# A change to a kernel

A Trainium2 kernel in raw Bass. Each change is traced through the code before it is run; then its result is given, and at the end why.

## The inputs

From the reference program:

~~~python
D_MODEL = 1024
BATCH = 1
SEQ = 512
DEPTH = 2
HEAD_DIM = 64
N_ATTN_HEADS = 8
ATTN_WIDTH = N_ATTN_HEADS * HEAD_DIM
DILATED_PATTERNS = ((128, 1), (512, 4), (2048, 16))
ROPE_THETA = 10000.0
NEG_INF = -1e30
N_DELTA_HEADS = 4
DELTA_DK = 128
DELTA_DV = 128
DELTA_K_WIDTH = N_DELTA_HEADS * DELTA_DK
DELTA_V_WIDTH = N_DELTA_HEADS * DELTA_DV
DELTA_CONV = 4
DELTA_CHUNK = 64
MIX_WIDTH = ATTN_WIDTH + DELTA_V_WIDTH
IN_COLS = 3 * ATTN_WIDTH + 2 * DELTA_K_WIDTH + 2 * DELTA_V_WIDTH + 2 * N_DELTA_HEADS
D_FF = 2816
FFN_CONV = 3
EPS = 1e-6
CHUNK = 64
POOL_WIDTH = D_MODEL // 2
POOL_WINDOWS = (2, 4, 8, 16)
N_POOL_GROUPS = len(POOL_WINDOWS)
POOL_GROUP = POOL_WIDTH // N_POOL_GROUPS
ATTN_WIDTH_2 = D_MODEL - POOL_WIDTH
N_HEADS = ATTN_WIDTH_2 // HEAD_DIM
ROPE_DIM = HEAD_DIM // 4
ROPE_THETA_2 = 500000.0
IDX_HEADS = 8
IDX_DIM = 64
IDX_ROPE_DIM = IDX_DIM // 4
TOPK_MAX = 256
Q_BLOCK = 64
D_FF_2 = 4 * D_MODEL
IN_WIDTH = sum(SPLITS)
def setup_inputs(seed=0):
    out = dict(first_inputs(seed))
    for name, value in second_inputs(seed + 1).items():
        if name != "x":
            out[name + "_2"] = value
    return out
def setup_inputs(seed=0):
    import zlib
    import numpy as np
    out = dict(_drawn_inputs(seed))
    spreads = {}
    factors = {'ffn_conv_b': 3.306,
     'g_pre_mix_2': 3.429,
     'pool_scale_2': 4.934,
     'g_post_mix_2': 4.716,
     'g_pre_ffn_2': 4.478,
     'g_post_ffn_2': 5.022}
    for name, (base, spread) in spreads.items():
        noise = np.random.default_rng([zlib.crc32(name.encode()), seed]).standard_normal(out[name].shape)
        drawn = base * np.exp(spread * noise) if base else spread * noise
        out[name] = __import__('jax').numpy.asarray(drawn.astype(out[name].dtype))
    for name, factor in factors.items():
        out[name] = (out[name] * factor).astype(out[name].dtype)
    return out
~~~

## The kernel

This version passes the check below. Parts that the changes do not touch are left out, as marked.

~~~python
from contextlib import ExitStack
import math
import numpy as np
import concourse.bass as bass
from concourse import mybir
F32 = mybir.dt.float32
F32R = mybir.dt.float32r
I32 = mybir.dt.int32
ALU = mybir.AluOpType
ACT = mybir.ActivationFunctionType
AX_X = mybir.AxisListType.X
P = 128
S = 512
D = 1024
KD = D // P
NT = S // P
LAYERS = 2
# ... lines 18 to 21 left out
HD = 64
HN = 4
CH = 64
# ... lines 25 to 41 left out
HALF_OF = ((28, 32), (HALF_A, HALF_B))
# ... lines 43 to 47 left out
N_PD2, N_PY2, N_ATT2, N_HID2 = 0, 4, 8, 12
PIECES = (8 + NJ, 12 + NH2)
# ... lines 50 to 52 left out
SLOTS = 2 * 4 * NT + 3
# ... lines 54 to 62 left out
        ahead = [[("scaled", t - 1, 0)], [("tile", t - 1, 0), ("gated", t - 1, 0)]] if t else [[], []]
# ... lines 64 to 93 left out
for _kind, _a, _k in ORDER:
    if _kind == "small":
        EVENT_OF["small"] = len(EVENT_OF)
    elif _kind == "pre":
        for _t in (2 * _a, 2 * _a + 1):
            EVENT_OF["pre", _t, _k] = len(EVENT_OF)
    elif _kind == "scan":
        EVENT_OF["scan", _a, _k] = len(EVENT_OF)
# ... lines 102 to 111 left out
for _u, _n in ((6, 2), (7, 3), (8, 3), (9, 3), (10, 3), (12, 2)):
    IX_AT[_u] = tuple(range(_y, _y + _n))
    _y += _n
assert _y == 16
TOP_AT, TOP_STEPS, _r, _r3 = {}, {}, 0, 0
for _u in range(10, IN2):
    _n, _n3 = 1 + (_u >= 18), int(_u >= 12)
    TOP_AT[_u] = [[(1, r), (2, r)] + [(3, q) for q in range(_r3, _r3 + _n3)][r - _r:r - _r + 1]
                  for r in range(_r, _r + _n)]
    _r += _n
    _r3 += _n3
# ... lines 123 to 135 stand in the diff
         ("cos1", S), ("sin1", S), ("count", S), ("turn1", P), ("turn2", P),
         ("upto", P), ("even", 1), ("odd", 1), ("causal", CH), ("level", 6 * CH), ("unit", CH), ("fold", 8), ("icnt", 16)]
CAT, _o = {}, 0
for _n, _w in CONST:
    CAT[_n] = (_o, _w)
# ... lines 141 to 147 left out
    at, o = {}, 0
    for n, w in table:
        at[n] = (o, w)
# ... lines 151 to 154 left out
PAR_W = -(-max(PAR1_W, PAR2_W) // 16) * 16
# ... lines 156 to 201 left out
        self.sem = ctx.enter_context(nc.semaphore(name))
        self.per, self.credit = per, credit
    def at(self, w, k):
        return self.credit + (LAYERS * self.per[0] if w.b else 0) + w.L * self.per[w.b] + k
class Where:
    def __init__(self, b, L):
        self.b, self.L = b, L
def build(nc, d):
    ctx = ExitStack()
    with ctx:
        def sb(name, shape, dt, c=ctx):
            return c.enter_context(nc.sbuf_tensor(name, shape, dt))
        def signal(name, first, second, credit=0):
            return Signal(ctx, nc, name, (first, second), credit)
        par = sb("par", [P, PAR_W], F32)
# ... lines 217 to 221 left out
        hH = sb("hH", [P, KD, S], F32R)
        hL = sb("hL", [P, KD, S], F32R)
        raw = sb("raw", [P, 2, KD * P], F32)
        wH = sb("wH", [P, 2, KD * P], F32R)
        wL = sb("wL", [P, 2, KD * P], F32R)
# ... lines 227 to 231 left out
        par_next = sb("par_next", [P, PAR_W], F32)
# ... lines 233 to 276 left out
        with ExitStack() as share:
# ... lines 278 to 287 left out
            pdH = sb("pdH", [P, 4, S], F32R, share)
            pdL = sb("pdL", [P, 4, S], F32R, share)
# ... lines 290 to 304 left out
        bank = [ctx.enter_context(nc.psum_tensor(f"bank{i}", [P, S], F32)) for i in range(8)]
        ACC = bank[0:2]
        STAT = bank[2]
        DB = bank[0:3]
        SC = bank[3:5]
        PT, OA, TRO = bank[5:8]
        OSUM, R1, WARM = bank[5], bank[6], bank[4]
        THIRD, FOURTH = bank[5], bank[7]
# ... lines 313 to 320 left out
        def prm(w, name, a, b):
            o = (PA2 if w.b else PA1)[name][0]
            return par[:, o + a:o + b]
# ... lines 324 to 331 left out
        piece_hi = signal("piece_hi", *PIECES)
        piece_lo = signal("piece_lo", *PIECES, 2)
# ... lines 334 to 345 left out
        x_ready = signal("x_ready", 2 * KD, 2 * KD, KD)
        h_high = signal("h_high", 2 * KD, 2 * KD)
        h_low = signal("h_low", 2 * KD, 2 * KD)
        acc_scaled = signal("acc_scaled", 12 + 2 * NJ, 0)
        par_loaded = signal("par_loaded", 16, 16)
        par_in = signal("par_in", 1, 1)
# ... lines 352 to 461 left out
        OUT = bank[7]
# ... lines 463 to 512 left out
        MT = (mT1, mT2)
# ... lines 514 to 516 left out
        def _(sp):
# ... lines 518 to 528 left out
            def halves(w, name, first_unit, p):
                second, j = divmod(p - HALF_OF[w.b][0], 4)
# ... lines 531 to 554 left out
            sp.wait_ge(x_ready.sem, x_ready.at(Where(1, LAYERS), 0))
            sp.dma_start(d["out"], x[:, :, :]).then_inc(stored, 16)
            sp.wait_ge(stored, 16)
            for s in range(2):
                sp.wait_ge(loaded[s].sem, loaded[s].at(Where(1, LAYERS), 16))
            sp.wait_ge(par_loaded.sem, par_loaded.at(Where(1, LAYERS), 16))
        @block.gpsimd
        def _(pool):
            for ring in (w_lo, piece_lo):
                pool.nop().then_inc(ring.sem, ring.credit)
            def w_low(w, i2, s):
                pool.wait_ge(w_hi.sem, w_hi.at(w, 2 * i2 + s + 1))
                pool.wait_ge(unit_done.sem, unit_done.at(w, 2 * i2 + s - 1))
                pool.tensor_tensor(wL[:, s, :], raw[:, s, :], wH[:, s, :].bitcast(F32),
                                   ALU.subtract).then_inc(w_lo.sem, 1)
            def next_low(w, i2, s):
                w_low(w, i2 + 1, s)
# ... lines 572 to 575 left out
            def third_low(w, half):
                pool.wait_ge(w_hi.sem, w_hi.at(w, FIRST[w.b][half] + 3))
                pool.tensor_tensor(wL[:, 1, :], raw[:, 0, :], wH[:, 1, :].bitcast(F32),
# ... lines 579 to 589 left out
                    w_low(w, p // 2, p % 2)
            def piece_low(w, n, src, dst, hi, shape=lambda ap: ap):
                pool.wait_ge(piece_hi.sem, piece_hi.at(w, n + 1))
# ... lines 593 to 606 stand in the diff
            pool.dma_start(posi, d["pos"].partition_broadcast(P)).then_inc(pos_in, 16)
            pool.dma_start(par_next[:, :], d["par"][0]).then_inc(par_loaded.sem, 16)
            w_low(Where(0, 0), 0, 0)
            second_low(Where(0, 0), 0)
            for q in range(4):
                pool.wait_ge(x_in[q], 16)
                pool.nop().then_inc(x_ready.sem, 2)
            for L in range(LAYERS):
                w = Where(0, L)
# ... lines 616 to 621 stand in the diff
                    next_low(w, u // 2, u % 2)
                def half_out(h):
                    if h % 2:
                        low_of(w, HALF_OF[0][0] + h // 2 + 2)
                for kind, a, k in ORDER:
                    if kind == "zout":
                        low_of(w, 26 + a)
                    if kind == "piece":
                        piece_low(w, N_ATT1 + a, att_piece(0, a), att_place(w, a, hL), att_place(w, a, hH), heads)
                    if kind == "gated":
                        piece_low(w, N_DN1 + a, piece[:, a % 2, :], out_place(a, hL), out_place(a, hH), heads)
# ... lines 633 to 646 left out
                def hidden_pair(i, q, units=(0, 1)):
                    for s in units:
                        next_low(w, i * 2 + q + 18, s)
                    piece_low(w, i * 2 + N_HID1 + q, piece[:, q, :], hidL1[:, bass.ds(i * 2 + q, 1), :],
                              hidH1[:, bass.ds(i * 2 + q, 1), :])
# ... lines 652 to 659 stand in the diff
                with pool.Fori(0, 11) as i:
                    for s in range(2):
                        next_low(w, 40 + i, s)
                next_low(w, 51, 0)
                second_low(next_layer(w), 0)
            for L in range(LAYERS):
                w = Where(1, L)
# ... lines 667 to 672 stand in the diff
                        low_of(w, u + 2)
                    j = turn_of(1, u)
                    if j is not None and j < N_ROT[1]:
# ... lines 676 to 680 left out
                    if 0 < u - POOL_U <= 4:
                        g = u - POOL_U - 1
                        piece_low(w, N_PD2 + g, piece[:, g % 2, :], pdL[:, g, :], pdH[:, g, :])
                    if u in (WPOOL + 1, WPOOL + 2):
                        for g in (0, 1) if u == WPOOL + 1 else (2, 3):
                            piece_low(w, N_PY2 + g, piece[:, g % 2, :], pdL[:, g, :], pdH[:, g, :])
                for n in range(SLOTS):
                    for h in HALVES_AT[n]:
                        if h % 2:
                            low_of(w, HALF_A + h // 2 + 2)
                    if n % 8 == 2 and n >= 10:
                        f = (n - 10) // 8
                        piece_low(w, N_ATT2 + f, piece[:, f % 2, :], att_place(w, f, hL), att_place(w, f, hH), heads)
# ... lines 694 to 700 left out
                for c in range(FCHUNKS):
                    with pool.Fori(1 - c, HCH // 2) as i:
                        for s in range(2):
                            next_low(w, i + 15 + 16 * c, s)
# ... lines 705 to 712 left out
        def _(act):
            for ring in (w_hi, unit_done, *acc_free, sq_used, sc_read, turn_done, ix_used):
                act.nop().then_inc(ring.sem, ring.credit)
            def w_high(w, i2, s):
                act.wait_ge(loaded[s].sem, loaded[s].at(w, 16 * (i2 + 1)))
                act.wait_ge(unit_done.sem, unit_done.at(w, 2 * i2 + s - 1))
                act.activation(wH[:, s, :], raw[:, s, :], ACT.Copy).then_inc(w_hi.sem, 1)
            def high_of(w, p):
                if w.b and p == WPOOL:
                    act.wait_ge(loaded[p % 2].sem, loaded[p % 2].at(w, 16 * (p // 2 + 1)))
                    act.activation(pwH[:, :], raw[:, p % 2, 0:S], ACT.Copy).then_inc(w_hi.sem, 1)
                else:
                    w_high(w, p // 2, p % 2)
            def next_high(w, i2, s):
                w_high(w, i2 + 1, s)
            def second_high(w, half):
                p = FIRST[w.b][half] + 1
                act.wait_ge(loaded[1].sem, loaded[1].at(w, 16 * (p // 2 + 1)))
                act.activation(second_of(w, half)[0], raw[:, 1, :], ACT.Copy).then_inc(w_hi.sem, 1)
            def third_high(w, half):
# ... lines 733 to 735 left out
                act.activation(wH[:, 1, :], raw[:, 0, :], ACT.Copy).then_inc(w_hi.sem, 1)
            def fourth_high(w, half):
                p = FIRST[w.b][half] + 3
                act.wait_ge(loaded[1].sem, loaded[1].at(w, 16 * (p // 2 + 1)))
                act.activation(fourth_of(w, half)[0], raw[:, 1, :], ACT.Copy).then_inc(w_hi.sem, 1)
            def use_table(name):
                act.preload_act_table_set(name)
            def unit_wait(w, i2, s):
                act.wait_ge(unit_done.sem, unit_done.at(w, 2 * i2 + s + 1))
            def piece_high(w, n, src, dst, shape=lambda ap: ap):
                act.wait_ge(piece_ready.sem, piece_ready.at(w, n + 1))
                act.activation(dst, shape(src), ACT.Copy).then_inc(piece_hi.sem, 1)
# ... lines 748 to 750 left out
            def output_root(w, half):
                act.wait_ge(sq_used.sem, sq_used.at(w, SQ_OUT[w.b][half] + KD))
                act.activation(root[:, 0, 0:NT], OSUM[:, 0:NT], ACT.Sqrt, bias=cst("eps"),
                               scale=1.0 / D).then_inc(out_root.sem, 1)
            def norm(w, half):
                r0 = SQ_NORM[w.b][half]
                first = w.b == 0 and type(w.L) is int and w.L == 0 and half == 0
                if not first:
                    third_high(w, half)
                if half == 0:
                    act.wait_ge(par_loaded.sem, par_loaded.at(w, 16))
                for k in range(KD):
                    act.wait_ge(x_ready.sem, x_ready.at(w, KD * (half - 1) + k + 1))
                    act.activation(hH[:, k, :], x[:, k, :], ACT.Copy,
# ... lines 765 to 770 left out
                act.activation(sq[:, 0, :], STAT[:, :], ACT.Copy).then_inc(parts_copied.sem, 1)
                act.wait_ge(norm_summed.sem, norm_summed.at(w, half + 1))
# ... lines 773 to 780 stand in the diff
                unit_wait(w, i2, s)
                act.wait_ge(turn_done.sem, turn_done.at(w, j - 1))
                src = THIRD if 2 * i2 + s == 2 else ACC[bank_i]
                act.activation(turn_src(w.b, j), src[:, :], ACT.Copy,
                               scale=scale).then_inc(acc_free[bank_i].sem, 1)
            def attention(w, n):
# ... lines 787 to 795 left out
                if 0 <= m < 32:
# ... lines 797 to 800 left out
                    act.activation(pt[m % 4][:, 0:wd], PT[:, 0:wd], ACT.Copy).then_inc(pt_copied.sem, 1)
                if n % 8 == 2 and n >= 10:
# ... lines 803 to 806 left out
                    act.activation(ao, OA[:, :], ACT.Copy).then_inc(sum_copied.sem, 1)
                if w.b and n % 8 == 2 and n >= 10:
                    f = (n - 10) // 8
                    piece_high(w, N_ATT2 + f, piece[:, f % 2, :], att_place(w, f, hH), heads)
            def first_half(w, h):
# ... lines 812 to 816 left out
                act.activation(MT[w.b][:, h, :], half_bank(w.b, h, 0)[:, :], ACT.Copy).then_inc(acc_free[bk].sem, 1)
                if h % 2:
                    high_of(w, p + 2)
            def second_halves(w):
                for h in range(KD):
# ... lines 822 to 826 left out
                    if h % 2 and h < KD - 1:
                        high_of(w, HALF_OF[w.b][1] + h // 2 + 2)
            def out_unit(w, k, s, j2, half, bank_i):
                unit_wait(w, j2, s)
                square(w, SQ_OUT[w.b][half] + k, k % 2, ACC[bank_i][:, :])
                act.activation(MT[w.b][:, k, :], ACC[bank_i][:, :], ACT.Copy)
                act.drain().then_inc(acc_free[bank_i].sem, 1)
            def gate_functions(w):
# ... lines 835 to 838 left out
                act.activation(gcol(EA, EA + 4), prm(w, "alog", 0, 4), ACT.Exp)
# ... lines 840 to 844 left out
            def rope_angles():
# ... lines 846 to 849 left out
                use_table(EXP)
            use_table(ROOT)
            act.wait_ge(const_in, 16)
            for L in range(LAYERS):
                w = Where(0, L)
                norm(w, 0)
                for u in range(24):
# ... lines 857 to 863 stand in the diff
                        if u == 6:
                            gate_functions(w)
                            use_table(EXP)
# ... lines 867 to 871 left out
                    act.activation(xconv(c), ACC[u % 2][:, :], ACT.Copy,
                                   scale=prm(w, "dconv", 4 * c + 3, 4 * c + 4)).then_inc(conv_in.sem, 1)
                    next_high(w, u // 2, u % 2)
# ... lines 875 to 883 left out
                for kind, a, k in ORDER:
                    if kind == "att":
                        attention(w, a)
                    elif kind == "zout":
                        high_of(w, 26 + a)
                    elif kind == "l2":
                        if a:
                            use_table("natural_log_exp_and_others")
# ... lines 892 to 913 left out
                    elif kind == "pre":
                        for t in (2 * a, 2 * a + 1):
# ... lines 916 to 923 left out
                            elif k == 4:
                                act.activation(xb[t][:, :, 0:CH], by_chunk(DB[e % 3]), ACT.Copy).then_inc(free.sem, 1)
                            elif k in (5, 8, 11, 14, 17):
                                act.activation(mb[t][:, :, 0:CH], by_chunk(DB[e % 3]), ACT.Copy).then_inc(free.sem, 1)
                            elif k == 21:
                                act.activation(dv[:, :, t * P:t * P + P], heads(DB[e % 3][:, :]), ACT.Copy).then_inc(free.sem, 1)
                            elif k == 22:
                                for p0, src in ((0, DB[e % 3]), (CH, SIDE[t % 2])):
                                    last = act.activation(dk[:, :, t * P + p0:t * P + p0 + CH], by_chunk(src), ACT.Copy)
# ... lines 933 to 942 left out
                    elif kind == "gated":
                        piece_high(w, N_DN1 + a, piece[:, a % 2, :], out_place(a, hH), heads)
                use_table(ROOT)
# ... lines 946 to 948 left out
                def hidden_pair(i, q, banks=ACC, units=((0, 0), (1, 0))):
                    i2 = i * 2 + q + 18
                    for s in range(2):
                        act.wait_ge(acc_scaled.sem, acc_scaled.at(w, i * 4 + 2 * q + s + 13))
                        act.activation(mT1[:, 2 * q + s, :], banks[s][:, :], ACT.Identity,
                                       bias=prmd(w, "fbias", i * 4 + 2 * q + s),
                                       scale=prmd(w, "fconv", i * 12 + 6 * q + 3 * s + 2)).then_inc(glu_in.sem, 1)
                        for s_, more in units:
                            if s_ == s:
                                next_high(w, i2 + more, s)
                        if s == 0:
                            act.wait_ge(acc_free[0].sem, acc_free[0].at(w, i2 + 5))
# ... lines 961 to 969 stand in the diff
                use_table(ROOT)
                for k in range(KD):
                    for u in range(2):
                        y = 3 * k + u
                        next_high(w, 40 + y // 2, y % 2)
# ... lines 975 to 978 left out
                    if k < KD - 1:
                        next_high(w, 40 + y // 2, y % 2)
                output_root(w, 1)
            for L in range(LAYERS):
                w = Where(1, L)
                norm(w, 0)
                for u in range(IN2):
# ... lines 986 to 989 left out
                        act.activation(ir[:, y % 4, 0:wd], index_bank(y)[:, 0:wd], ACT.Relu,
                                       scale=HD ** -0.5).then_inc(ix_relu.sem, 1)
# ... lines 992 to 998 stand in the diff
                        piece_high(w, N_PD2 + g, piece[:, g % 2, :], pdH[:, g, :])
                    if u in (WPOOL + 1, WPOOL + 2):
                        for g in (0, 1) if u == WPOOL + 1 else (2, 3):
                            piece_high(w, N_PY2 + g, piece[:, g % 2, :], pdH[:, g, :])
                for n in range(SLOTS):
                    for h in HALVES_AT[n - 1] if n else ():
                        first_half(w, h)
                    attention(w, n)
                use_table(ROOT)
# ... lines 1008 to 1010 left out
                def hidden(c, i, s):
                    bk, n = (33 + s) % 2, N_HID2 + HCH * c + s
                    act.wait_ge(acc_free[bk].sem, acc_free[bk].at(w, i + 12 * c + 18 + s + 1))
                    act.wait_ge(piece_lo.sem, piece_lo.at(w, i * 2 + n - 1))
# ... lines 1015 to 1019 left out
                for c in range(FCHUNKS):
                    with act.Fori(1 - c, HCH // 2) as i:
                        for s in range(2):
                            hidden(c, i, s)
                            next_high(w, i + 15 + 16 * c, s)
                    for k in range(KD):
                        bk = (49 + k) % 2
                        next_high(w, k + 23 + 16 * c, 0)
# ... lines 1028 to 1030 left out
                        if c == 0:
                            act.activation(mT2[:, k, :], ACC[bk][:, :], ACT.Copy).then_inc(acc_free[bk].sem, 1)
# ... lines 1033 to 1035 left out
                        if c == 0 or k < KD - 1:
                            next_high(w, k + 23 + 16 * c, 1)
                output_root(w, 1)
        @block.vector
        def _(dve):
            def new_piece(w, n):
                dve.wait_ge(piece_lo.sem, piece_lo.at(w, n - 1))
            def low(w, half, k):
                dve.wait_ge(h_high.sem, h_high.at(w, KD * half + k + 1))
                dve.scalar_tensor_tensor(hL[:, k, :], x[:, k, :], pre_weight(w, half, k), hH[:, k, :].bitcast(F32),
                                         ALU.mult, ALU.subtract).then_inc(h_low.sem, 1)
            def residual(w, half, name, after):
                m = MT[w.b]
                dve.wait_ge(out_root.sem, out_root.at(w, half + 1))
                dve.reciprocal(root[:, 1, 0:NT], root[:, 0, 0:NT]).then_inc(out_inv.sem, 1)
                dve.wait_ge(out_spread.sem, out_spread.at(w, half + 1))
# ... lines 1052 to 1061 stand in the diff
                for k in range(KD):
                    low(w, half, k)
                dve.wait_ge(norm_root.sem, norm_root.at(w, half + 1))
                dve.reciprocal(rtok[:, :], root[:, 0, 0:NT]).then_inc(norm_inv.sem, 1)
            def layer_after(w):
                if w.L + 1 < LAYERS:
                    return Where(w.b, w.L + 1), 0
                return (Where(1, 0), 0) if w.b == 0 else None
            def sum_output(w, half, of_bank=None):
                r0 = SQ_OUT[w.b][half]
                for k in range(KD):
                    if of_bank:
                        of_bank(k)
                    if 1 <= k < KD - 1:
                        dve.wait_ge(sq_ready.sem, sq_ready.at(w, r0 + k + 1))
                        first = sq[:, 0, :] if k == 1 else SQ_SUM[w.b][:, :]
                        dve.tensor_tensor(SQ_SUM[w.b][:, :], first, sq[:, k % 2, :],
                                          ALU.add).then_inc(sq_used.sem, 2 if k == 1 else 1)
                        dve.drain()
                dve.drain().then_inc(sq_summed.sem, 1)
            def add_half(w, h):
# ... lines 1083 to 1088 left out
                dve.tensor_tensor(m[:, h, :], m[:, h, :], half_bank(w.b, h, 1)[:, :],
                                  ALU.add).then_inc(acc_free[bk].sem, 1)
# ... lines 1091 to 1102 left out
            def norm_scales(w):
                dve.wait_ge(rstd_ready.sem, rstd_ready.at(w, 1))
                dve.wait_ge(par_in.sem, par_in.at(w, 1))
# ... lines 1106 to 1114 left out
            def turn_finish(w, j):
# ... lines 1116 to 1118 left out
                if j < N_ROT[w.b]:
# ... lines 1120 to 1126 left out
                    dve.tensor_tensor(turn_dst(w.b, j), t1, t2, ALU.add).then_inc(turn_done.sem, 1)
# ... lines 1128 to 1133 left out
            def attention(w, n):
# ... lines 1135 to 1153 left out
                if n % 8 == 2 and n >= 10:
# ... lines 1155 to 1159 left out
                    elif f >= 2:
                        dve.wait_ge(piece_lo.sem, piece_lo.at(w, 0))
# ... lines 1162 to 1305 left out
            dve.wait_ge(par_loaded.sem, par_loaded.at(Where(0, 0), 16))
            lows(Where(0, 0), 0)
            for L in range(LAYERS):
# ... lines 1309 to 1339 left out
                for kind, a, k in ORDER:
# ... lines 1341 to 1349 left out
                    elif kind == "pre":
                        delta_pre(w, 2 * a, k)
                        delta_pre(w, 2 * a + 1, k)
                        if (a, k) == (1, 20):
                            dve.wait_ge(piece_lo.sem, piece_lo.at(w, N_ATT1 + 2))
# ... lines 1355 to 1364 left out
                def hidden_pair(i, q, banks=ACC):
                    for s in range(2):
                        buf = mT1[:, 2 * q + s, :]
                        dve.wait_ge(unit_done.sem, unit_done.at(w, i * 4 + 37 + 2 * q + s))
                        dve.tensor_tensor(banks[s][:, :], banks[s][:, :], rstd[:, :],
                                          ALU.mult).then_inc(acc_scaled.sem, 1)
                        dve.wait_ge(glu_in.sem, glu_in.at(w, i * 4 + 2 * q + s + 1))
                        for lag in (1, 2):
                            last = dve.scalar_tensor_tensor(
                                buf[:, lag:S], banks[s][:, 0:S - lag],
                                prmd(w, "fconv", i * 12 + 6 * q + 3 * s + 2 - lag), buf[:, lag:S],
                                ALU.mult, ALU.add)
                            if lag == 1:
                                dve.drain()
                        last.then_inc(acc_free[s].sem, 1)
                    dve.drain()
                    dve.wait_ge(gelu_done.sem, gelu_done.at(w, i * 2 + q + 1))
                    new_piece(w, i * 2 + N_HID1 + q)
                    dve.tensor_tensor(piece[:, q, :], mT1[:, 2 * q, :], mT1[:, 2 * q + 1, :],
                                      ALU.mult).then_inc(piece_ready.sem, 1)
# ... lines 1385 to 1391 left out
            def index_score(w, y):
# ... lines 1393 to 1397 left out
                else:
                    dve.scalar_tensor_tensor(score, r, iw[:, i, h:h + 1], score, ALU.mult,
                                             ALU.add).then_inc(ix_used.sem, 1)
# ... lines 1401 to 1452 left out
            for L in range(LAYERS):
# ... lines 1454 to 1494 left out
                def add_chunk(k):
                    bk = (49 + k) % 2
                    dve.wait_ge(unit_done.sem, unit_done.at(w, 46 + 32 * (FCHUNKS - 1) + 2 * k + 2))
                    dve.tensor_tensor(mT2[:, k, :], mT2[:, k, :], ACC[bk][:, :], ALU.add).then_inc(acc_free[bk].sem, 1)
# ... lines 1499 to 1501 left out
        def _(pe):
# ... lines 1503 to 1507 left out
            def unit(w, i2, s, bk, a2, tiles, rhs_hi, rhs_lo, first=True, last=True, pieces=None, w0=0, done=True,
# ... lines 1509 to 1512 left out
                for k in range(tiles):
                    if pieces is not None:
                        n = whole[1] if whole[0] <= k < whole[1] else k + 1
                        pe.wait_ge(piece_lo.sem, piece_lo.at(w, pieces + n))
                    c = (w0 + k) * P
                    hi, lo = own or (wH[:, s, :], wL[:, s, :])
                    for j, (wt, rhs) in enumerate(((hi, rhs_hi(k)), (lo, rhs_hi(k)), (hi, rhs_lo(k)))):
                        mm = pe.matmul((out or ACC[bk])[:, :], wt[:, c:c + P], rhs, start=first and k == 0 and j == 0,
# ... lines 1521 to 1528 left out
                mm.then_inc(unit_done.sem, 1)
# ... lines 1530 to 1533 left out
            def token_sums(out, squares, **group):
                for t in range(NT):
                    mm = pe.matmul(out(t), squares[:, t * P:t * P + P], cst("ones", 0, 1), **group)
                return mm
            def add_token_sums(bank_, squares, first, last):
                for t in range(NT):
                    mm = pe.matmul(bank_[:, t:t + 1], squares[:, t * P:t * P + P], cst("ones", 0, 1),
                                   start=first and t == 0, stop=last and t == NT - 1)
                return mm
            def spread_tokens(bank_, inv):
                for t in range(NT):
                    mm = pe.matmul(bank_[:, t * P:t * P + P], inv[:, t:t + 1].broadcast_to([P, P]), ident,
                                   start=True, stop=True)
                return mm
            def first_three(w, i2, banks, a2, half):
# ... lines 1549 to 1565 left out
                def low_step(k, u):
                    mm = pe.matmul(out[u][:, :], three[u][0][:, k * P:k * P + P], hL[:, k, :], start=False,
                                   stop=k == KD - 1)
                    if k == KD - 1:
                        mm.then_inc(unit_done.sem, 1)
                norm_parts(w, half)
                for k in range(KD):
                    pe.wait_ge(h_low.sem, h_low.at(w, KD * half + k + 1))
# ... lines 1574 to 1585 left out
            def norm_parts(w, half):
                r0 = SQ_NORM[w.b][half]
                for k in range(KD):
                    pe.wait_ge(sq_ready.sem, sq_ready.at(w, r0 + k + 1))
                    q = 32 * (k % 4)
                    mm = pe.matmul(STAT[q:q + 32, :], cst("ones", 0, 32), MT[w.b][:, k, :], start=k < 4, stop=k >= 4)
                mm.then_inc(sq_used.sem, KD)
# ... lines 1593 to 1598 left out
            def output_sum(w, half):
# ... lines 1600 to 1603 left out
                add_token_sums(OSUM, sq[:, (KD - 1) % 2, :], False, True).then_inc(sq_used.sem, 1)
                pe.wait_ge(out_inv.sem, out_inv.at(w, half + 1))
                spread_tokens(R1, root[:, 1, :]).then_inc(out_spread.sem, 1)
# ... lines 1607 to 1635 left out
            def narrow(w):
                pe.wait_ge(gates_in.sem, gates_in.at(w, 1))
                for k in range(KD):
                    q = 32 * (k % 4)
                    mm = pe.matmul(TRO[q:q + 32, :], gate_weights(w.b)[:, k, :], x[:, k, :], start=k < 4, stop=k >= 4)
                mm.then_inc(gates_raw.sem, 1)
# ... lines 1642 to 1649 left out
            def pool_mix(w, g):
# ... lines 1651 to 1653 left out
                pe.wait_ge(piece_lo.sem, piece_lo.at(w, N_PD2 + g + 1))
                if g >= 2:
                    pe.wait_ge(piece_ready.sem, piece_ready.at(w, N_PY2 + g - 1))
                c = g * P
                pe.matmul(MIX[g % 2][:, :], pwH[:, c:c + P], pdH[:, g, :], start=True, stop=False)
                pe.matmul(MIX[g % 2][:, :], pwL[:, c:c + P], pdH[:, g, :], start=False, stop=False)
                pe.matmul(MIX[g % 2][:, :], pwH[:, c:c + P], pdL[:, g, :], start=False,
                          stop=True).then_inc(unit_done.sem if g == 1 else pool_done.sem, 1)
            def half_step(w, h, k, second):
                p, (bk, a) = HALF_OF[w.b][second] + h // 2, half_at(w.b, h, second)
                out = half_bank(w.b, h, second)
                if k == 0:
                    if h % 2 == 0:
# ... lines 1667 to 1674 stand in the diff
                if w.b and not second:
                    high, low = pdH[:, k, :], pdL[:, k, :]
                else:
                    r = k + 4 * second
                    high, low = hH[:, r, :], hL[:, r, :]
                pe.matmul(out[:, :], wH[:, p % 2, c:c + P], high, start=k == 0, stop=False)
                pe.matmul(out[:, :], wL[:, p % 2, c:c + P], high, start=False, stop=False)
# ... lines 1682 to 1687 stand in the diff
                    pe.wait_ge(w_lo.sem, w_lo.at(w, u + 1))
                    pe.wait_ge(sc_read.sem, sc_read.at(w, 32))
                    pe.wait_ge(acc_free[h % 2].sem, acc_free[h % 2].at(w, u // 2))
                c, out = k * P, SC[h % 2]
                pe.matmul(out[:, :], wH[:, u % 2, c:c + P], hH[:, k, :], start=k == 0, stop=False)
                pe.matmul(out[:, :], wL[:, u % 2, c:c + P], hH[:, k, :], start=False, stop=False)
                mm = pe.matmul(out[:, :], wH[:, u % 2, c:c + P], hL[:, k, :], start=False, stop=k == KD - 1)
                if k == KD - 1:
                    mm.then_inc(unit_done.sem, 1)
            def attention(w, n, fill=()):
# ... lines 1698 to 1701 left out
                if n < 32 and n % 2 == 0:
                    pe.wait_ge(sc_read.sem, sc_read.at(w, n))
                    f, i, _ = att_step(n)
                    for h in range(2):
                        pe.matmul(SC[h][:, 0:P * (i + 1)], q[h * HD:h * HD + HD, f, i * P:i * P + P],
# ... lines 1707 to 1713 stand in the diff
                    pe.wait_ge(prob.sem, prob.at(w, m + 1))
                    if m:
                        pe.wait_ge(pt_copied.sem, pt_copied.at(w, m))
                    for j in range(i + 1):
# ... lines 1718 to 1724 stand in the diff
                    pe.wait_ge(pt_copied.sem, pt_copied.at(w, 2 * p + 2))
                    if p % 4 == 0 and p >= 4:
                        pe.wait_ge(piece_ready.sem, piece_ready.at(w, n0 + p // 4))
                        pe.wait_ge(sum_copied.sem, sum_copied.at(w, p // 4))
                    for j in range(i + 1):
                        for h in range(2):
                            mm = pe.matmul(TRO[h * HD:h * HD + HD, f * P:f * P + P],
                                           v[:, j, (2 * f + h) * HD:(2 * f + h) * HD + HD],
                                           pt[(2 * p + h) % 4][:, j * P:j * P + P], start=j == 0, stop=j == i)
                    mm.then_inc(pv_done.sem, 2)
                    pe.wait_ge(rsum.sem, rsum.at(w, 2 * p + 2))
                    for h in range(2):
                        c = RS + (2 * p + h) % 8
                        mm = pe.matmul(OA[h * HD:h * HD + HD, f * P:f * P + P], st[:, c:c + 1].broadcast_to([P, HD]),
                                       ident, start=True, stop=True)
                    if p % 4 == 3:
                        mm.then_inc(sum_spread.sem, 1)
# ... lines 1742 to 1749 left out
            def delta_small(w):
# ... lines 1751 to 1756 left out
                for i, name in enumerate(("even", "odd")):
                    pe.matmul(out[i * CH:i * CH + CH, 16:32], cst(name).broadcast_to([P, CH]), gcol(G_, G_ + 16),
                              start=True, stop=True)
                    mm = pe.matmul(out[:, 32 + 16 * i:48 + 16 * i], cst(name).broadcast_to([P, P]),
                                   gcol(G_, G_ + 16), start=True, stop=True)
                mm.then_inc(d_done.sem, 1)
            def delta_pre(w, t, k):
# ... lines 1764 to 1784 left out
                for h in range(HN):
                    wide = out[:, h * P:h * P + P]
                    if k == 0:
                        mm = pe.matmul(wide, gv[:, G_ + 4 * t + h:G_ + 4 * t + h + 1].broadcast_to([P, P]), cst("upto"),
                                       start=True, stop=True)
                        continue
                    if k in (19, 20):
                        mm = pe.transpose(wide, (dk if k == 19 else dv)[:, h, tc], ident)
                        continue
                    for p0 in (0, CH):
                        ch, cols = slice(p0, p0 + CH), slice(t * P + p0, t * P + p0 + CH)
# ... lines 1796 to 1816 left out
                        mm = pe.matmul(o, *two, start=True, stop=True)
                mm.then_inc(d_done.sem, 1)
            def delta_scan(w, c, j):
# ... lines 1820 to 1823 left out
                if j == 0:
# ... lines 1825 to 1828 left out
                    for h in range(HN):
                        mm = pe.matmul(out[p0:p0 + CH, h * P:h * P + P], dk[:, h, cc], old[:, h, :],
                                       start=True, stop=True)
                elif j == 1:
                    out = start(w, e, ev_scan(c, 0))
                    for h in range(HN):
                        mm = pe.matmul(out[:, h * P:h * P + P], kdec[p0:p0 + CH, t, h, :], vn[p0:p0 + CH, h, :],
                                       start=True, stop=True)
                mm.then_inc(d_done.sem, 1)
            def delta_out(w, t):
# ... lines 1839 to 1845 left out
                for h in range(HN):
# ... lines 1847 to 1850 left out
                    for p0 in (0, CH):
                        mm = pe.matmul(OUT[p0:p0 + CH, h * P:h * P + P], qkT[p0:p0 + CH, t, h, 0:CH],
                                       vn[p0:p0 + CH, h, :], start=False, stop=True)
                mm.then_inc(out_done.sem, 1)
# ... lines 1855 to 1917 left out
            with pe.Fori(0, LAYERS) as L:
                w = Where(1, L)
                first_three(w, 0, (0, 1), (0, 0), 0)
                for u in range(IN2):
# ... lines 1922 to 1934 left out
                    if u == 0:
                        narrow(w)
# ... lines 1937 to 1947 stand in the diff
                first_three(w, 15, (1, 0), (18, 19), 1)
                unit(w, 16, 1, 0, 20, KD, h_hi, h_lo, own=fourth_of(w, 1))
                for c in range(FCHUNKS):
                    with pe.Fori(2 - 2 * c, HCH // 2) as i:
# ... lines 1952 to 1970 left out
def kernel(**inputs):
# ... lines 1972 to 1976 left out
    for l in range(LAYERS):
# ... lines 1978 to 2022 left out
~~~

## The check

Each version is built for the chip and then run in the instruction-level simulator with its race detector on. The run must end, and the outputs must be finite and agree with the reference within bounds. A version can fail by a data race, a semaphore race, a deadlock, NaN or inf, wrong values, a read of memory that it has not written, or a refusal by the build. The simulator fills memory that was never written with NaN and refuses most reads of bytes that still belong to an earlier tile.

## Change 1, to the kernel above

~~~diff
--- before.py
+++ after.py
@@ -123,13 +123,19 @@
 assert _r == TOPK // 8
 for _i, _q in enumerate(range(_r3, TOPK // 8)):
     TOP_STEPS[2 * _i + 1] = [(3, _q)]
-FILL, _f = [], 0
+FILL_AHEAD = 6
+FILL, _f = [], FILL_AHEAD
 for _n in range(SLOTS):
-    _k = min(4 * KD - _f, (2, 1)[_n % 2] if _n < 16 else (1, 0)[_n % 2])
+    _k = min(4 * KD - _f, (2, 1)[_n % 2] if _n < 12 else (1, 0)[_n % 2])
     FILL.append(tuple(range(_f, _f + _k)))
     _f += _k
 assert _f == 4 * KD
 HALVES_AT = {n: [i // 4 for i in steps if i % 4 == 3] for n, steps in enumerate(FILL)}
+for _n in range(SLOTS - 3, SLOTS):
+    assert not FILL[_n]
+    FILL[_n] = (_f, _f + 1)
+    _f += 2
+HALVES_AT[0] = [i // 4 for i in range(FILL_AHEAD) if i % 4 == 3] + HALVES_AT[0]
 TWO_PI = (6.28125, 0.0019350051879882812, 2 * math.pi - 6.28125 - 0.0019350051879882812)
 PI_BELOW = 3.1415925
 CONST = [("ident", P), ("ones", P), ("invf", 1), ("eps", 1), ("one", 1), ("qscale", 1), ("kscale", 1), ("halfpi", 1),
@@ -593,14 +599,15 @@
                 pool.tensor_tensor(dst, shape(src), hi.bitcast(F32), ALU.subtract).then_inc(piece_lo.sem, 1)
             def layer_params(w):
                 pool.wait_ge(par_in.sem, par_in.at(w, 1))
-                pool.wait_ge(h_low.sem, h_low.at(w, KD))
-                pool.dma_start(par_next[:, :], d["par"][w.L + (w.b * LAYERS + 1)]).then_inc(par_loaded.sem, 16)
                 gates = prm(w, "gates", 0, KD * 8).rearrange("p (k c) -> p k c", c=8)
                 pool.memset(gate_weights(w.b), 0.0)
                 pool.drain()
                 pool.tensor_tensor(gate_weights(w.b)[:, :, 0:8], gates,
                                    prm(w, "pre", 0, KD).unsqueeze(2).broadcast_to([P, KD, 8]),
                                    ALU.mult).then_inc(gates_in.sem, 1)
+            def params_next(w):
+                pool.wait_ge(h_low.sem, h_low.at(w, KD))
+                pool.dma_start(par_next[:, :], d["par"][w.L + (w.b * LAYERS + 1)]).then_inc(par_loaded.sem, 16)
             def level(w, t, l):
                 pool.tensor_tensor(eb[t][:, :, 0:CH], ab[t][:, :, 0:CH],
                                    over_heads(cst("level", l * CH, l * CH + CH)), ALU.mult).then_inc(lt_ready.sem, 1)
@@ -616,6 +623,7 @@
                 third_low(w, 0)
                 layer_params(w)
                 fourth_low(w, 0)
+                params_next(w)
                 for u in range(2, 24):
                     if u == 2:
                         pool.wait_ge(const_rest, 16)
@@ -652,8 +660,9 @@
                 third_low(w, 1)
                 fourth_low(w, 1)
                 next_low(w, 19, 0)
+                next_low(w, 19, 1)
                 piece_low(w, N_HID1, piece[:, 0, :], hidL1[:, 0, :], hidH1[:, 0, :])
-                hidden_pair(0, 1, (1,))
+                hidden_pair(0, 1, ())
                 with pool.Fori(1, NJ // 2) as i:
                     for q in range(2):
                         hidden_pair(i, q)
@@ -667,6 +676,7 @@
                 third_low(w, 0)
                 layer_params(w)
                 fourth_low(w, 0)
+                params_next(w)
                 pool.wait_ge(rope_scaled.sem, rope_scaled.at(w, 1))
                 for u in range(IN2):
                     if u >= 2:
@@ -773,8 +783,10 @@
                 act.activation(root[:, 0, 0:NT], STAT[:, 0:NT], ACT.Sqrt, bias=cst("eps"),
                                scale=1.0 / (32 * D)).then_inc(norm_root.sem, 1)
                 if half == 0:
+                    act.activation(par[:, :], par_next[:, :], ACT.Copy).then_inc(par_in.sem, 1)
                     use_table(EXP)
-                    act.activation(par[:, :], par_next[:, :], ACT.Copy).then_inc(par_in.sem, 1)
+                elif w.b == 0:
+                    use_table("gelu_apprx_tanh_and_others")
                 act.wait_ge(norm_spread.sem, norm_spread.at(w, half + 1))
                 act.activation(rstd[:, :], STAT[:, :], ACT.Copy).then_inc(rstd_ready.sem, 1)
             def turn_input(w, j, i2, s, bank_i, scale):
@@ -857,7 +869,9 @@
                     slots = ATT_AT.get(u + 1, ())
                     if u < 12:
                         turn_input(w, u, u // 2, u % 2, u % 2, HD ** -0.5 if u < 4 else 1.0)
-                        if u >= 2:
+                        if u == 1:
+                            next_high(w, 1, 0)
+                        elif u >= 3:
                             next_high(w, u // 2, u % 2)
                         if u == 2 and L == 0:
                             rope_angles()
@@ -961,9 +975,8 @@
                             act.activation(mT1[:, 2 * q, :], mT1[:, 2 * q, :],
                                            ACT.Gelu_apprx_tanh).then_inc(gelu_done.sem, 1)
                     piece_high(w, i * 2 + N_HID1 + q, piece[:, q, :], hidH1[:, bass.ds(i * 2 + q, 1), :])
-                use_table("gelu_apprx_tanh_and_others")
-                hidden_pair(0, 0, units=((0, 1),))
-                hidden_pair(0, 1, (THIRD, FOURTH), ((1, 0),))
+                hidden_pair(0, 0, units=((0, 1), (1, 1)))
+                hidden_pair(0, 1, (THIRD, FOURTH), ())
                 with act.Fori(1, NJ // 2) as i:
                     for q in range(2):
                         hidden_pair(i, q)
@@ -992,7 +1005,9 @@
                     j = turn_of(1, u)
                     if j is not None:
                         turn_input(w, j, u // 2, u % 2, acc_of(w, u)[0], HD ** -0.5 if 5 <= j < 9 else 1.0)
-                    if u >= 2:
+                    if u == 1:
+                        high_of(w, 4)
+                    elif u >= 3:
                         high_of(w, u + 2)
                     if 0 < u - POOL_U <= 4:
                         g = u - POOL_U - 1
@@ -1052,10 +1067,11 @@
                 if after and after[1] == 0:
                     dve.wait_ge(par_loaded.sem, par_loaded.at(after[0], 16))
                 for k in range(KD):
-                    dve.scalar_tensor_tensor(m[:, k, :], m[:, k, :], prm(w, name, k, k + 1), R1[:, :],
+                    scaled = OSUM[:, :] if k == 0 else m[:, k, :]
+                    dve.scalar_tensor_tensor(scaled, m[:, k, :], prm(w, name, k, k + 1), R1[:, :],
                                              ALU.mult, ALU.mult)
                     dve.drain()
-                    dve.tensor_tensor(x[:, k, :], x[:, k, :], m[:, k, :], ALU.add).then_inc(x_ready.sem, 1)
+                    dve.tensor_tensor(x[:, k, :], x[:, k, :], scaled, ALU.add).then_inc(x_ready.sem, 1)
                 if after:
                     lows(*after)
             def lows(w, half):
@@ -1667,8 +1683,10 @@
                         pe.wait_ge(w_lo.sem, w_lo.at(w, p + 1))
                     pe.wait_ge(acc_free[bk].sem, acc_free[bk].at(w, a))
                 if h == 0 and w.b:
-                    if k == 0:
-                        pe.wait_ge(piece_lo.sem, piece_lo.at(w, (N_ATT2 if second else N_PY2) + 4))
+                    if second:
+                        pe.wait_ge(piece_lo.sem, piece_lo.at(w, N_ATT2 + k + 1))
+                    elif k == 0:
+                        pe.wait_ge(piece_lo.sem, piece_lo.at(w, N_PY2 + 4))
                 elif h == 0 and k == 0:
                     pe.wait_ge(piece_lo.sem, piece_lo.at(w, N_DN1 + NT if second else N_ATT1 + 4))
                 c = h % 2 * 512 + k * P
@@ -1682,6 +1700,11 @@
                 mm = pe.matmul(out[:, :], wH[:, p % 2, c:c + P], low, start=False, stop=k == 3)
                 if k == 3:
                     mm.then_inc(unit_done.sem if h % 2 else half_done.sem, 1)
+            def half_fill(w, i):
+                if i < 4 * KD:
+                    half_step(w, i // 4, i % 4, 0)
+                else:
+                    half_step(w, (i - 4 * KD) // 3, (i - 4 * KD) % 3, 1)
             def gate_step(w, h, k):
                 u = 24 + h
                 if k == 0:
@@ -1707,7 +1730,7 @@
                                   k[h * HD:h * HD + HD, f, 0:P * (i + 1)], start=True,
                                   stop=True).then_inc(sc_done.sem, 1)
                 for i in fill[0:1]:
-                    half_step(w, i // 4, i % 4, 0)
+                    half_fill(w, i)
                 m = n - 1
                 if 0 <= m < 32:
                     f, i, h = att_step(m)
@@ -1718,7 +1741,7 @@
                         tr = pe.transpose(PT[:, j * P:j * P + P], sc[:, m % 2, j * P:j * P + P], ident)
                     tr.then_inc(pt_done.sem, 1)
                 for i in fill[1:2]:
-                    half_step(w, i // 4, i % 4, 0)
+                    half_fill(w, i)
                 if n >= 4 and n % 2 == 0:
                     p = (n - 4) // 2
                     f, i, _ = att_step(2 * p)
@@ -1937,11 +1960,15 @@
                     if u == 2:
                         narrow_turn(w)
                 turn(w, turn_of(1, IN2 - 1))
+                for i in range(FILL_AHEAD):
+                    half_step(w, i // 4, i % 4, 0)
                 for n in range(SLOTS):
                     attention(w, n, FILL[n])
                     if n < 16:
                         keep_warm(STAT, 1)
-                for h in range(KD):
+                for h in range(2):
+                    half_step(w, h, 3, 1)
+                for h in range(2, KD):
                     for k in range(4):
                         half_step(w, h, k, 1)
                 output_sum(w, 0)
~~~

### Trace

1. The hunks, in order.
- Tables: `FILL_AHEAD = 6`; `FILL` starts at 6, its threshold moves to 12, slots 32 to 34 get indices 32 to 37; `HALVES_AT[0]` gains entries.
- Pool: `layer_params` loses its `h_low` wait and the `par_next` DMA; `params_next` issues both after `fourth_low`.
- Pool, FFN: `next_low(w, 19, 1)` moves ahead of the first hidden piece.
- Act `norm`: the `par` copy precedes `use_table(EXP)`; the gelu table load moves into half 1 for b=0.
- Act projections: unit 4's high part is made at u=1, not u=2, in both blocks.
- Act FFN: unit 41's high part moves from pair (0,1) to pair (0,0), s=1.
- DVE `residual`: the k=0 product goes to `OSUM` (bank 5), not `m[:, 0, :]`.
- PE: `half_step` waits per piece for the second half; `half_fill` is new; six steps run before slot 0, and steps (h=0,1; k=0..2) of the second half run in slots 32 to 34.

2. The table by hand. `SLOTS` = 2*4*4+3 = 35. Twelve slots of 2,1 take `_f` from 6 to 24. Slots 12, 14, ..., 26 take one each, reaching 32, so `assert _f == 4 * KD` holds. Slots 27 to 34 are empty, so `assert not FILL[_n]` holds for 32, 33, 34. They receive (32,33), (34,35), (36,37). `attention` consumes `fill[0:1]` and `fill[1:2]`, so all six run.

3. Are completions still counted correctly? `HALVES_AT` is made before the tail is added, so indices above 31 add no first halves. Step 3 (h=0) is in the ahead group and step 7 in slot 0: `HALVES_AT[0]` = [0] + [1]. Act runs both at n=1, then h=2 (i=11, slot 3) at n=4. Step 31 is in slot 26, so `first_half(w, 7)` is at n=27. Each h appears once, in order.

4. Can the earlier fills block PE? Step 8 (h=2, k=0) is the first fill of slot 1 and, if banks alternate, needs `first_half(0)`. Act issues that at the start of n=1, and PE has issued slot 0's scores and step 3 by then; slot 1's transposes are not needed. Step 16 (slot 6) needs weights A+2: act makes them after h=1 at n=1, the pool in its slot 0. Step 24 (slot 12) needs A+3, made after h=3 (step 15, slot 5). In slot 26 the pool does `low_of` for A+5 before attention piece 2; that waits for act at n=27, whose slot 26 needs the DVE piece but not the pool's low of it. If `new_piece` is what guards piece 2, it asks only for piece 0's low part. PE first asks for piece 2's low part in slot 33. No cycle.

5. The tail. `half_fill` maps 32..37 to h=0 k=0,1,2, then h=1 k=0,1,2. The loop `for h in range(2)` adds k=3 for both, then h=2..7 follow. Each group has `start` at k=0 and `stop` at k=3, and completion order stays h=0, h=1. Two groups are open together; the Trainium skill's PSUM page warns that a second `first_mm` clears the bits of another group in the same bank. Are these two in one bank? `half_bank` and `half_at` are left out. The printed `acc_free` use suggests alternation, which separates them, but no printed line settles it.

6. Operands of the tail. k=0 needs `piece_lo` at N_ATT2+1, k=1 +2, k=2 +3, k=3 +4. The pieces are produced at n=10, 18, 26, 34, so k=0..2 in slots 32 and 33 wait on earlier work only. k=3 runs after slot 34. h=1 has no wait, but its k=0..2 follow h=0's on the same queue, and its k=3 follows h=0's k=3. This needs piece f at row 4+f; `att_place` is left out. Weights B: act makes them after h=5, step 23, slot 11, if `HALF_B` is A+4, with the h=0 wait on `w_lo` at p+1. The banks freed by h=6 and h=7 come at act slots 19 and 27.

7. `params_next`. What protects `par_next`? It is read by act's copy into `par`, and presumably by DVE `lows` through `pre_weight`. `layer_params` has waited for `par_in`, and `params_next` keeps `h_low.at(w, KD)` before the DMA. Both of these readers are covered. The gate memset no longer waits for `h_low`; `par_in` follows act's `x_ready` waits and `norm_summed`, so every DVE instruction before the lows is covered. The lows touch x, hH, hL and weights; the gate buffer must stay apart from these, and `narrow` reads x together with it. `fourth_low` depends on no next-layer load.

8. The table moves. Copy is filler in every set according to the Trainium skill's ScalarE page, so the `par` copy under ROOT is fine. In half 1 the Sqrt is issued before the gelu load and the rest of `norm` is a Copy. The removed load stood after three unprinted lines; `hidden_pair` itself uses Identity and gelu.

9. Unit 4 at u=1. `next_high(w, 1, 0)` is `w_high(w, 2, 0)`, waiting for `unit_done` 3 and the third load of slot 0. Units 0..2 end in `first_three`, independent of act's u=1 work. `turn_input` for u=1 precedes the wait, so unit 3's bank is not withheld. Is fourth_high still ahead of it in the `w_hi` count? The loop lines from 857 to 863 are all in the diff and do not contain it, so it must sit in `norm`. At u=3 unit 5 follows: 4, 5, 6, none skipped. Block 1 has the same sequence with `high_of(w, 4)`.

10. Units 40 and 41. `hidden_pair(0, 0, units=((0, 1), (1, 1)))` calls `next_high(19, 0)` at s=0 and `next_high(19, 1)` at s=1. The latter waits for `unit_done` 40, that is units 36..39. Unit 39 uses its own fourth weights, whose low part the pool made before, and its bank is the separate `FOURTH`. Nothing act does later feeds it on the printed lines. The pool takes 40, 41, then piece 0, matching act. The loop at i=1 starts with `next_high(20, 0)`, unit 42. Closed.

11. `OSUM` as scratch. The product reads `m` (SBUF), a pointer scalar and `R1` (bank 6): one PSUM tensor input, fp32 output. The add reads x and `OSUM`: again one. Previous users: PE's sums precede act's root through `sq_used`, and DVE waits for `out_root`. Next user: `THIRD` is also bank 5, written by `first_three` of the next half. Its matmul needs `hH[:, 0, :]`, which act makes after `x_ready` for k=0, incremented by the very add that reads `OSUM`. Only k=0 uses the bank, so PE cannot enter early; the kept `dve.drain()` separates write and read. PE's exact `h_high` wait is left out, but the data dependence requires one.

12. `first_half(0)` now writes `mT2` at act slot 1 instead of 3. Whether `mT2` shares bytes with index buffers is in lines left out; no conflict is visible.

13. Weighing. No certain fault was found. The riskiest new access is the product in bank 5, closed by `.then_inc(x_ready.sem, 1)` on its reader before `hH` row 0 can exist. The remaining risk lies in the unprinted half banks for slots 32 to 34 and in the earlier `mT2` writes. The forecast is a pass.

Verdict before the run: it passes the check (chance of passing: 76 in 100).

### Result

The version failed with a data race.

~~~text
RaceCondition: Single-core race (core 0)
READ(hL) without proper synchronization with prior op WRITE(hL) which is Pool instruction #374, but this READ is only synchronized with Pool instructions through #373.
Prior Instruction I-1320 :  PL TensorTensor wait:S[piece_hi]>=70 out=[dt.float32r@hL_set+2176:[[4096, 128], [512, 4], [1, 128]]] in=[dt.float32@piece_set+512:[[1024, 128], [1, 512]], dt.float32@hH_set+2176:[[4096, 128], [512, 4], [1, 128]]] op=AluOpType.subtract  update:S[piece_lo]++1
Current Instruction I-16885 :  PE Matmult out=[dt.float32@bank1_set:[[512, 128], [1, 512]]] in=[dt.float32r@hL_set+2048:[[4096, 128], [1, 512]], dt.float32r@wH_set:[[2048, 128], [1, 128]]] start_tensor_calc=False stop_tensor_calc=False tile_size=(128, 128) tile_position=(0, 0) 
~~~

## Trying a fix

The message names a PE read at `hL` offset 2048 = 4*512, row 4 in full, as moving operand for `bank1`, against the Pool's subtract into offset 2176 = 2048 + 128. That write covers four rows, columns 128 to 255, so piece 1 is token tile 1 of rows 4 to 7, not one row. The changed wait `N_ATT2 + k + 1` gives step k=0 in slot 32 only piece 0: PE is synchronised through Pool #373, and #374 wrote piece 1. Steps 1 and 2 have the same slip. Waiting for all four pieces there would deadlock, since piece 3 needs slot 34. The repair must cut the early work by token tile: all four k over the columns of pieces 0 to 2 in slots 32 to 34, piece 3's columns afterwards. This keeps the tail filled.

~~~diff
--- before.py
+++ after.py
@@ -1684,8 +1684,6 @@
                     pe.wait_ge(acc_free[bk].sem, acc_free[bk].at(w, a))
                 if h == 0 and w.b:
-                    if second:
-                        pe.wait_ge(piece_lo.sem, piece_lo.at(w, N_ATT2 + k + 1))
-                    elif k == 0:
-                        pe.wait_ge(piece_lo.sem, piece_lo.at(w, N_PY2 + 4))
+                    if k == 0:
+                        pe.wait_ge(piece_lo.sem, piece_lo.at(w, (N_ATT2 if second else N_PY2) + 4))
                 elif h == 0 and k == 0:
                     pe.wait_ge(piece_lo.sem, piece_lo.at(w, N_DN1 + NT if second else N_ATT1 + 4))
@@ -1701,9 +1699,26 @@
                 if k == 3:
                     mm.then_inc(unit_done.sem if h % 2 else half_done.sem, 1)
+            def half_tile(w, h, f):
+                p, (bk, a) = HALF_OF[w.b][1] + h // 2, half_at(w.b, h, 1)
+                out = half_bank(w.b, h, 1)
+                if f == 0:
+                    if h == 0:
+                        pe.wait_ge(w_lo.sem, w_lo.at(w, p + 1))
+                    pe.wait_ge(acc_free[bk].sem, acc_free[bk].at(w, a))
+                if h == 0:
+                    pe.wait_ge(piece_lo.sem, piece_lo.at(w, N_ATT2 + f + 1))
+                t0 = f * P
+                for k in range(4):
+                    c = h % 2 * 512 + k * P
+                    for j, (wt, rhs) in enumerate(((wH, hH), (wL, hH), (wH, hL))):
+                        mm = pe.matmul(out[:, t0:t0 + P], wt[:, p % 2, c:c + P], rhs[:, k + 4, t0:t0 + P],
+                                       start=k == 0 and j == 0, stop=k == 3 and j == 2)
+                if f == 3:
+                    mm.then_inc(unit_done.sem if h % 2 else half_done.sem, 1)
             def half_fill(w, i):
                 if i < 4 * KD:
                     half_step(w, i // 4, i % 4, 0)
                 else:
-                    half_step(w, (i - 4 * KD) // 3, (i - 4 * KD) % 3, 1)
+                    half_tile(w, (i - 4 * KD) // 3, (i - 4 * KD) % 3)
             def gate_step(w, h, k):
                 u = 24 + h
@@ -1968,5 +1983,5 @@
                         keep_warm(STAT, 1)
                 for h in range(2):
-                    half_step(w, h, 3, 1)
+                    half_tile(w, h, 3)
                 for h in range(2, KD):
                     for k in range(4):
~~~

Tile f reads only the columns of piece f and waits for `N_ATT2 + f + 1`; pieces 0 to 2 come from slots up to 26, so slots 32 to 34 close no cycle. Each column group finishes before the next `start` clears its bank's bits, and the two completion increments stay single and in order. The new risks are the left-out `half_bank` layout, overlap tests on strided columns, and a later fault that this stop hid. These weigh less than the closed fault. Chance of passing: 80 in 100.

The patched version passed the check.

The run confirms the fix in the simulator: no race remains and the values agree. Each of the six early steps now reads only its piece's columns. The tiles of `h == 0` wait for that piece; those of `h == 1` have no wait of their own and are covered because they follow the `h == 0` tile of the same piece on PE's queue. The patch cures the fault and adds no excess order. It keeps the filled tail of slots 32 to 34 and gives up whole-row matmuls for `h < 2`, in favour of 128-column ones. No other printed place needs mending. The patched version was not run on a chip.

## Why change 1 failed

A consumer that reads a full row must wait for every piece that writes columns of that row. The layout follows from the attention code: `p // 4` numbers the piece, and each piece supplies all four rows. The kernel before the change kept the rule with one wait at k=0 for `N_ATT2 + 4`, after the slots.

A chip would be harmed. PE issues the steps of slots 32 to 34 before slot 34's product for p=15, which feeds piece 3, and the Trainium skill's TensorE page says that matmuls run in program order. The last 128 columns that they read therefore cannot be current.

The trace in hindsight. Step 6 went wrong where it gave k=0 the need of `N_ATT2+1`, k=1 of +2 and k=2 of +3, resting on "piece f at row 4+f". That these steps wait on earlier work only is true, but it rules out a deadlock and not a race; h=1's k=0..2, which follow them, inherit waits that lack piece 3. That layout was named as unprinted and then used to close the step. Printed PE code contradicts it: `TRO[h * HD:h * HD + HD, f * P:f * P + P]` is filled over four values of p, the wait on `piece_ready` comes only at `p % 4 == 0`, and `sum_spread` rises at `p % 4 == 3`. The 128-column slots inside a piece are thus head pairs f, while `p // 4` numbers the piece. The replaced wait for all four pieces before k=0 pointed the same way.

Step 13 then ranked the half banks and `mT2` as the remaining risks and left out this wait. The patched version passes with both still in place.

Step 4 also miscounts: step 15 stands in slot 6, not slot 5, because slots 0 to 5 take 6 to 14. Weights A+3 therefore come from act at n=7, still ahead of slot 12, so its conclusion holds.

To carry over. When one wait for all pieces is split into a wait per contraction step, work out from the producer which rows and columns one piece writes, and compare them with everything one step reads. If pieces cut the columns, a consumer that reads whole rows must wait for all of them; to start earlier it must be cut by columns too.
